# A change to a kernel

A Trainium2 kernel in Tile. Each change is traced through the code before it is run; then its result is given, and at the end why.

## The inputs

From the reference program:

~~~python
D_MODEL = 1024
BATCH = 1
SEQ = 256
DEPTH = 2
D_MIX = D_MODEL
HEAD_DIM = 64
N_Q_HEADS = 8
N_KV_HEADS = 2
GQA_GROUP = N_Q_HEADS // N_KV_HEADS
D_ATTN = N_Q_HEADS * HEAD_DIM
D_KV = N_KV_HEADS * HEAD_DIM
WINDOW = 128
ATT_BLOCK = 128
N_BUCKETS = 32
MAX_DISTANCE = 128
D_CONV = D_MIX // 4
CONV_WIDTH = 3
D_SGU = D_MIX // 4
SGU_GROUPS = 4
SGU_GROUP_DIM = D_SGU // SGU_GROUPS
SGU_CHUNK = 128
IN_SPLITS = (D_ATTN, D_KV, D_KV, D_CONV, D_CONV, D_CONV, D_SGU, D_SGU)
D_IN = D_ATTN + 2 * D_KV + 3 * D_CONV + 2 * D_SGU
PEER_HEADS = 8
PEER_TOPK = 16
N_KEYS = 128
N_EXPERTS = N_KEYS * N_KEYS
PEER_QDIM = 256
PEER_HALF = PEER_QDIM // 2
PEER_TOKEN_BLOCK = 128
EPS = 1e-6
NEG_INF = -1e30
kernel_name = "hybrid_conv_swa_sgu_peer_adaln"
_drawn_inputs = setup_inputs
def setup_inputs(seed: int = 0) -> dict:
    key = jax.random.key(seed)
    ks = jax.random.split(key, 20)
    f32 = jnp.float32
    nrm = lambda k, shape, s: jax.random.normal(k, shape, f32) * s
    return {
        "x": nrm(ks[0], (BATCH, SEQ, D_MODEL), 1.0),
        "c": nrm(ks[1], (BATCH, D_MODEL), 1.0),
        "rel_bias": nrm(ks[2], (N_BUCKETS, N_Q_HEADS), 0.5),
        "w_ada": nrm(ks[3], (DEPTH, D_MODEL, 6 * D_MODEL), 0.5 * D_MODEL ** -0.5),
        "b_ada": nrm(ks[4], (DEPTH, 6 * D_MODEL), 0.02),
        "norm1_g": 1.0 + nrm(ks[5], (DEPTH, D_MODEL), 0.02),
        "norm2_g": 1.0 + nrm(ks[6], (DEPTH, D_MODEL), 0.02),
        "w_in": nrm(ks[7], (DEPTH, D_MODEL, D_IN), D_MODEL ** -0.5),
        "q_norm_g": 1.0 + nrm(ks[8], (DEPTH, HEAD_DIM), 0.02),
        "k_norm_g": 1.0 + nrm(ks[9], (DEPTH, HEAD_DIM), 0.02),
        "attn_sink": nrm(ks[10], (DEPTH, N_Q_HEADS), 0.5),
        "conv_w": nrm(ks[11], (DEPTH, CONV_WIDTH, D_CONV), CONV_WIDTH ** -0.5),
        "sgu_w": nrm(ks[12], (DEPTH, SGU_GROUPS, SGU_CHUNK, SGU_CHUNK), SGU_CHUNK ** -0.5),
        "sgu_b": 1.0 + nrm(ks[13], (DEPTH, SGU_GROUPS, SGU_CHUNK), 0.02),
        "out_norm_g": 1.0 + nrm(ks[14], (DEPTH, D_MIX), 0.02),
        "w_out": nrm(ks[15], (DEPTH, D_MIX, D_MODEL), D_MIX ** -0.5),
        "peer_wq": nrm(ks[16], (DEPTH, D_MODEL, PEER_HEADS * PEER_QDIM), D_MODEL ** -0.5),
        "peer_sub_keys": nrm(ks[17], (DEPTH, PEER_HEADS, 2, N_KEYS, PEER_HALF), PEER_HALF ** -0.5),
        "peer_down": nrm(ks[18], (DEPTH, N_EXPERTS, D_MODEL), D_MODEL ** -0.5),
        "peer_up": nrm(ks[19], (DEPTH, N_EXPERTS, D_MODEL), 0.5 * PEER_HEADS ** -0.5),
    }
def setup_inputs(seed=0):
    import zlib
    import numpy as np
    out = dict(_drawn_inputs(seed))
    spreads = {}
    factors = {'norm1_g': 5.384,
     'norm2_g': 8.0,
     'q_norm_g': 8.0,
     'k_norm_g': 8.0,
     'attn_sink': 8.0,
     'sgu_b': 8.0,
     'out_norm_g': 6.218}
    for name, (base, spread) in spreads.items():
        noise = np.random.default_rng([zlib.crc32(name.encode()), seed]).standard_normal(out[name].shape)
        drawn = base * np.exp(spread * noise) if base else spread * noise
        out[name] = __import__('jax').numpy.asarray(drawn.astype(out[name].dtype))
    for name, factor in factors.items():
        out[name] = (out[name] * factor).astype(out[name].dtype)
    return out
~~~

## The kernel

This version passes the check below. Parts that the changes do not touch are left out, as marked.

~~~python
from collections import deque
from contextlib import ExitStack
import concourse.bass as bass
import concourse.tile as tile
from concourse import mybir
from concourse._compat import with_exitstack
from concourse.masks import make_identity
F32 = mybir.dt.float32
F32R = mybir.dt.float32r
F16 = mybir.dt.float16
U32 = mybir.dt.uint32
AF = mybir.ActivationFunctionType
OP = mybir.AluOpType
AX = mybir.AxisListType
P = 128
DEPTH = 2
S = 256
DC = 8
D = 1024
# ... lines 20 to 22 left out
V_ADA, V_N1, V_N2, V_OG, V_SINK, V_CONV, V_QG, V_KG, NVEC = 0, 48, 56, 64, 72, 80, 86, 87, 88
SH1, SC1, G1, SH2, SC2, G2 = (8 * i for i in range(6))
NP = 64
RAW = 7
AHEAD = 300
GROUPS = ("q0", "q1", "kv", "sv", "cc", "ch", "cb", "su")
IN_ORDER = ('q0', 'q1', 'kv', 'sv', 'cc', 'ch', 'cb', 'su')
WHOLE_IN = ((0, 1, 2, 3, 4, 5, 6, 7, 8, 9, 10, 11, 12, 13, 14, 15), (0, 1))
WHOLE_PQ = (0, 1)
WHOLE_OUT = ((4, 5), ())
OUT_ORDER = ((4, 5, 1, 0, 2, 6, 7, 3), (4, 5, 0, 3, 2, 1, 6, 7))
PLAN0 = ((5, 'qk_sums'), (7, 'k_norm lg01'), (8, 'exp sm01'), (9, 'v_tok lg00 sm00'), (10, 'lg10 lg11'), (11, 'pt01 pt00 cz'), (12, 'sm11 inv0 sm10 sg'), (13, 'pt10 pt11 pv0 inv1 ao0'), (14, 'cy as0 gs4 pv1 an0'), (15, 'gn4 mix'), (16, 'ao1 as1 sqrt'), (18, 'an1'), (19, 'gs6'), (20, 'gn6'))
# ... lines 35 to 54 stand in the diff
FILL = 1.5
FILL_DOWN = (2.2, 2.1)
EARLY = (112, 116, 96, 100, 64, 68)
SUMS_AT = 5
def token_sets(n):
    out, off = [], 0
    for m in (64, 32, 16, 8):
        if n & m:
            out.append((off, m))
            off += m
    assert off == n and len(out) <= 3
    return out
@with_exitstack
def hybrid_trunk(ctx: ExitStack, tc: tile.TileContext, x_in, c_in, vec_in, w_ada, w_in, w_out, w_pq,
                 keys, down, down_rows, up, rel_bias, sgu_w, sgu_b, out):
    nc = tc.nc
    consts = ctx.enter_context(tc.tile_pool(name="consts", bufs=1))
    stream = ctx.enter_context(tc.tile_pool(name="stream", bufs=1))
    work = ctx.enter_context(tc.tile_pool(name="work", bufs=1))
    psum = ctx.enter_context(tc.tile_pool(name="psum", bufs=1, space=bass.MemoryType.PSUM))
    dram = ctx.enter_context(tc.tile_pool(name="dram", bufs=1, space=bass.MemoryType.DRAM))
# ... lines 76 to 84 left out
    nc.vector.scalar_tensor_tensor(centre, bdiag, -1.0 / 64, ident, op0=OP.mult, op1=OP.add)
# ... lines 86 to 88 left out
    iota2 = consts.tile([P, P, 2], F16, name="iota2")
    nc.gpsimd.iota(iota2, pattern=[[1, P], [0, 2]], base=0, channel_multiplier=0,
                   allow_small_or_imprecise_dtypes=True)
    iota16 = consts.tile([P, 16, 16], F16, name="iota16")
    nc.gpsimd.iota(iota16, pattern=[[1, 16], [0, 16]], base=0, channel_multiplier=0,
                   allow_small_or_imprecise_dtypes=True)
    vec = consts.tile([P, DEPTH, NVEC], F32, name="vec")
# ... lines 96 to 98 left out
    picks = consts.tile([P, S // 4, 2, 4], F16, name="picks")
    parts = consts.tile([P, 2, S], F32, name="parts")
    chosen = consts.tile([P, 2, P], F32, name="chosen")
    pairs = consts.tile([P, 2, S - min(DENSE)], F32, name="pairs")
    fold = [consts.tile([P, S - t], F32, name=f"fold{n}") for n, t in enumerate(DENSE)]
    for n, t in enumerate(DENSE):
# ... lines 105 to 108 left out
    def region(at, *shape):
        n = 1
        for s in shape:
            n *= s
        v = flat[:, at:at + n]
        if len(shape) == 2:
            v = v.rearrange("p (a b) -> p a b", b=shape[1])
        elif len(shape) == 3:
            v = v.rearrange("p (a b c) -> p a b c", b=shape[1], c=shape[2])
        return v
# ... lines 119 to 131 left out
    R_YS = region(37 * S, DC, S)
    R_BIAS = region(45 * S, 8, S)
    R_SW = region(53 * S, 4, P)
    R_SB = region(55 * S, 2, P)
    R_L0 = region(64 * S, 8, P)
    R_L1 = region(68 * S, 8, S)
    R_PT = region(76 * S, 6, 4 * P)
    R_VN = region(88 * S, 2, 256)
    R_MX = region(92 * S, 2, S)
    R_H = region(37 * S, DC, S)
    R_QT = region(64 * S, 16, S)
# ... lines 143 to 149 stand in the diff
    R_CAND = region(96 * S, 8, 80)
    R_OH = region(104 * S, 4, S).rearrange("p a b -> p (a b)").bitcast(F16).rearrange(
        "p (h i k) -> p h i k", h=8, i=16)
    R_TE = region(64 * S, 16, S).rearrange("p a b -> p (a b)").bitcast(F16).rearrange(
        "p (b h j i k) -> p b h j i k", b=2, h=8, j=2, i=16)
    R_TS = region(112 * S, 2, 8 * 32)
    R_TI = region(114 * S, 2, 8 * 32)
    R_SCR = region(116 * S, 2, 256)
    R_PK = region(118 * S, 10, P)
    jobs = deque()
    ready = deque()
    raws = {}
    cact = region(123 * S, 4, S).rearrange("p a b -> p (a b)")
    nc.sync.dma_start(cact, bass.AP(tensor=c_in.tensor, offset=c_in.offset, ap=[[0, P], [1, D]]))
    nc.sync.dma_start(X, x_in)
    nc.scalar.activation(cact, cact, AF.Silu)
    class Src:
        credit = 0.0
        loaded = 0
        cast = 0
        seq = []
# ... lines 171 to 176 stand in the diff
            kind, src, raw = Src.seq[Src.loaded]
            if kind == "aside":
                raw = stream.tile([P, D], F32, name="aside", tag=("hi", "lo")[Src.aside % 2], bufs=3)
                Src.aside += 1
            elif kind != "early":
                raw = stream.tile([P, D], F32, name="raw", tag="raw", bufs=RAW)
            if kind == "second":
                Src.later.append((Src.loaded, raw, src))
            else:
                nc.sync.dma_start(raw, src)
            raws[Src.loaded] = raw
            Src.loaded += 1
    fills = deque(), deque()
    def run_fill(budget):
        Src.credit = min(budget, Src.credit + budget)
        while (fills[0] or fills[1]) and Src.credit > 0:
# ... lines 193 to 204 stand in the diff
            nc.vector.tensor_add(m, m, vec[:, layer, V_ADA + lo:V_ADA + lo + n])
            if lo // 8 in (SC1 // 8, SC2 // 8):
# ... lines 207 to 213 stand in the diff
        k = Src.cast
        if k >= len(Src.seq):
            return False
        dma_ahead(k + 1)
        while Src.later and Src.ring[Src.later[0][0]] <= Src.ring[k + 1] - 1 + RAW - QUEUE_LAG:
            nc.scalar.dma_start(*Src.later.pop(0)[1:])
        kind, _, arg = Src.seq[k]
        raw = raws.pop(k)
        Src.cast += 1
        if kind == "aside":
            Src.asides.append((k, lambda: ada_chunk(arg[0], arg[1], raw)))
        elif kind == "ada":
            ada_chunk(arg[0], arg[1], raw)
        elif kind in ("whole", "early", "second"):
            ready.append((raw, None))
        else:
            hi = stream.tile([P, D], F32R, name="hi", tag="hi", bufs=3)
            lo = stream.tile([P, D], F32R, name="lo", tag="lo", bufs=3)
            def low():
                if arg is None:
                    nc.vector.tensor_sub(lo, raw, hi.bitcast(F32))
                else:
                    nc.vector.scalar_tensor_tensor(lo, raw, arg, hi.bitcast(F32), op0=OP.mult,
                                                   op1=OP.subtract)
            with tc.high_priority(offset=AHEAD):
                if arg is None:
                    nc.scalar.copy(hi, raw)
                else:
                    nc.scalar.activation(hi, raw, AF.Copy, scale=arg)
                if late is None:
                    low()
                else:
                    late.append(low)
            ready.append((hi, lo))
        load_more(k)
        return True
    def run_aside(least=4):
        if Src.asides and Src.asides[0][0] <= Src.cast - least:
            Src.asides.popleft()[1]()
    def run_late(late):
        while late:
            late.pop(0)()
    def next_chunk(ahead=2, late=None):
        while len(ready) < 1 + ahead and cast_step(late):
            pass
        return ready.popleft()
    mods = [consts.tile([P, 48], F32, name=f"mod{i}") for i in range(DEPTH)]
    def ada(layer, groups, kind="ada"):
        return [(kind, w_ada[layer, p], (layer, p)) for g in groups for p in range(8 * g, 8 * g + 8)]
    def mix(a, b, first=0, last=None):
        last = len(a) if last is None else last
        o, used = list(a[:first]), 0
        for n, t in enumerate(a[first:]):
            o.append(t)
            want = min(len(b), len(b) * (n + 1) // max(1, last - first))
            o += b[used:want]
            used = want
        return o + b[used:]
    def mats(src, layer, n, kind="mat"):
        return [(kind, src[layer, p], None) for p in range(n)]
    seq = []
    for layer in range(DEPTH):
        body = [("whole" if n in WHOLE_IN[layer] else "mat", w_in[layer, n], None) for n in range(16)]
        tail = [("whole" if k in WHOLE_OUT[layer] else "mat", w_out[layer, k], vec[:, layer, V_OG + k:V_OG + k + 1])
                for k in OUT_ORDER[layer]]
        if layer == 0:
            first = []
            for d in range(DC):
                first += [("ada", w_ada[0, o + d], (0, o + d)) for o in (SC1, SH1)]
            head = [("early", b[1], region(at * S, 4, S).rearrange("p a b -> p (a b)"))
                    for b, at in zip(body, EARLY)]
# ... lines 285 to 302 stand in the diff
        Src.ring.append(Src.ring[-1] + was if Src.ring else 0)
        was = t[0] not in ("early", "aside")
    Src.ring.append(Src.ring[-1] + was)
    dma_ahead(RAW)
    def products(dst, w, cols, k, start, stop, **kw):
        hi, lo = w
        if lo is None:
            nc.tensor.matmul(dst, hi[:, cols], k[0], start=start, stop=stop, **kw)
            return
        nc.tensor.matmul(dst, hi[:, cols], k[0], start=start, stop=False, **kw)
        nc.tensor.matmul(dst, lo[:, cols], k[0], start=False, stop=False, **kw)
        nc.tensor.matmul(dst, hi[:, cols], k[1], start=False, stop=stop, **kw)
    def part(w, whole, d):
        return (whole[:, d, :],) if w[1] is None else (hh[:, 0, d, :S], hh[:, 1, d, :S])
# ... lines 317 to 320 left out
    def bank(tag, bufs):
        return psum.tile([P, 512], F32, name=tag, tag=tag, bufs=bufs)
# ... lines 323 to 332 left out
        nc.scalar.activation(spare, after, func, scale=0.0, bias=eps)
    def updates(acc, mod, g):
        return [lambda d=d: nc.vector.scalar_tensor_tensor(
            X[:, d, :], acc[d // 2][:, (d % 2) * S:(d % 2 + 1) * S], mod[:, g + d:g + d + 1], X[:, d, :],
            op0=OP.mult, op1=OP.add) for d in range(DC)]
# ... lines 338 to 341 left out
    def inv_rms(ss):
        r = work.tile([P, 2], F32, name="rn", tag="rn", bufs=2)
        rstd(r, ss[:, :2], D)
        return spread(r)[:, :S]
    def scaled(dst, mod, sc, sh, rs, d):
        nc.vector.scalar_tensor_tensor(R_H[:, d, :], X[:, d, :], mod[:, sc + d:sc + d + 1], rs,
                                       op0=OP.mult, op1=OP.mult)
        nc.scalar.activation(dst, R_H[:, d, :], AF.Identity, bias=mod[:, sh + d:sh + d + 1])
    def first_norm():
# ... lines 351 to 357 left out
        scaled(R_HF[:, 0, :], mods[0], SC1, SH1, rs, 0)
        return [lambda d=d: (cast_step(), cast_step(), scaled(R_HF[:, d, :], mods[0], SC1, SH1, rs, d)) if d else None
                for d in range(DC)]
    def bridge(layer, sc, sh, update, late):
        mod = mods[layer]
# ... lines 363 to 379 left out
        for d in range(DC):
            nc.scalar.activation(R_U[:, d, :S], X[:, d, :], AF.Copy, scale=mod[:, sc + d:sc + d + 1])
# ... lines 382 to 392 left out
        r = work.tile([P, 2], F32, name="rn", tag="rn", bufs=2)
        rstd(r, ss[:, :2], D)
# ... lines 395 to 398 left out
        shift = work.tile([P, 2], F32, name="shift", tag="shift", bufs=2)
# ... lines 400 to 431 left out
    def first_chunks(ps, steps):
        n = 2 * len(ps)
        w = [next_chunk(ahead=0) for _ in range(n)]
        for d in range(DC):
            steps[d]()
# ... lines 437 to 439 left out
    def tables(layer, after=None):
        if after is not None:
# ... lines 442 to 448 left out
    def tables_rest(layer):
        nc.gpsimd.affine_select(R_SW, R_SW, pattern=[[0, 4], [1, P]], compare_op=OP.is_ge, fill=0.0,
                                base=0, channel_multiplier=-1)
        nc.gpsimd.memset(R_Z[:, :, 0:2], 0.0)
        qg = work.tile([P, 1], F32, name="qg", tag="qg", bufs=1)
        nc.vector.tensor_scalar(qg, vec[:, layer, V_QG:V_QG + 1], 0.125, None, op0=OP.mult)
# ... lines 455 to 460 left out
    def mixing(layer, qg, update=None, late=None):
        mod = mods[layer]
        def first_q(y, shift):
            b = work.tile([P, 2], F32, name="sq", tag="sq", bufs=1)
            nc.vector.tensor_scalar(b, shift, qg, None, op0=OP.mult)
# ... lines 466 to 468 left out
        def evac(n, ps):
            pair = GROUPS.index(IN_ORDER[n])
            if pair < 2:
                nc.scalar.activation(R_P[:, 2 * pair:2 * pair + 2, :].rearrange("p a b -> p (a b)"), ps,
                                     AF.Copy, scale=qg)
                nc.scalar.activation(R_SQ[:, 2 * pair:2 * pair + 2, :].rearrange("p a b -> p (a b)"), ps,
                                     AF.Square)
            else:
                nc.scalar.activation(R_P[:, 2 * pair:2 * pair + 2, :].rearrange("p a b -> p (a b)"), ps,
                                     AF.Copy)
                if pair == 2:
                    nc.scalar.activation(R_SQ[:, 4, :], ps[:, :S], AF.Square)
        rq = work.tile([P, 20], F32, name="rq", tag="rq", bufs=1)
        def qk_sums():
            ss = bank("g", 2)
            for b in range(2):
                for c in range(5):
                    at = (b * 4 + c) * 2 if c < 4 else 16 + 2 * b
                    nc.tensor.matmul(ss[:, at:at + 2], R_SQ[:, c, b * P:(b + 1) * P], bdiag[:, 0:128:64],
                                     start=True, stop=True)
            rstd(rq, ss[:, :20], 64)
        def k_norm():
# ... lines 491 to 496 left out
            nc.vector.scalar_tensor_tensor(R_KN[:, 0, :], R_P[:, 4, :], vec[:, layer, V_KG:V_KG + 1],
                                           ps[:, :S], op0=OP.mult, op1=OP.mult)
# ... lines 499 to 504 left out
        ms = [work.tile([P, 4, 8], F32, name=f"m{b}", tag=f"m{b}", bufs=1) for b in range(2)]
        sink = vec[:, layer, V_SINK:V_SINK + 8]
        def logits(b, kv):
# ... lines 508 to 510 left out
            for c0 in range(0, 4, per):
# ... lines 512 to 516 left out
                for c in range(c0, c0 + per):
                    h, at = 4 * kv + c, (b * 4 + c) * 2 + kv
                    nc.vector.scalar_tensor_tensor(ls[b][:, h, :], ps[:, (c - c0) * w:(c - c0 + 1) * w],
                                                   rq[:, at:at + 1], R_BIAS[:, h, S - w:],
                                                   op0=OP.mult, op1=OP.add)
        def softmax(b, kv):
# ... lines 523 to 525 left out
            nc.vector.tensor_scalar(m[:, 1, hs], m[:, 0, hs], -1.0, None, op0=OP.mult)
            nc.vector.tensor_sub(m[:, 2, hs], sink[:, hs], m[:, 0, hs])
            for h in range(4 * kv, 4 * kv + 4):
                nc.scalar.activation(ls[b][:, h, :], ls[b][:, h, :], AF.Exp, bias=m[:, 1, h:h + 1],
                                     accum_out=m[:, 3, h:h + 1])
# ... lines 531 to 533 left out
        def p_trans(b, kv):
            for sb in range(b + 1):
# ... lines 536 to 539 left out
                at = kv if b == 0 else 2 + 2 * sb + kv
                nc.scalar.copy(R_PT[:, at, :], ps)
        pvs = {}
        def pv(b, kv):
# ... lines 544 to 546 left out
            for sb in range(b + 1):
                at = kv if b == 0 else 2 + 2 * sb + kv
                nc.tensor.matmul(pvs[b][rows, :], R_VT[:, sb, rows], R_PT[:, at, :], start=(sb == 0),
# ... lines 550 to 564 left out
        def attn_sums(b):
# ... lines 566 to 569 left out
            r = work.tile([P, 1], F32, name="ra", tag="ra", bufs=2)
            rstd(r, ps[:, 0:1], 512)
            return r
        def whole_norm(chunks, t, r):
            for c in chunks:
                nc.vector.scalar_tensor_tensor(R_M[:, c, t], R_Y[:, c, t], vec[:, layer, V_OG + c:V_OG + c + 1],
                                               r, op0=OP.mult, op1=OP.mult)
# ... lines 577 to 590 left out
        def sgu_norm():
            ps = bank("g", 2)
            for b in range(2):
                for c in range(2):
                    at = (2 * b + c) * P
                    nc.tensor.matmul(ps[:, at:at + P], R_P[:, 6 + c, b * P:(b + 1) * P], centre,
                                     start=True, stop=True)
            st = work.tile([P, 8], F32, name="st", tag="st", bufs=1)
# ... lines 599 to 604 left out
        def sgu_mix():
            ps = bank("g", 2)
            for c in range(2):
                for b in range(2):
                    at = (2 * c + b) * P
                    for g in range(2):
                        rows = slice(64 * g, 64 * g + 64)
                        nc.tensor.matmul(ps[rows, at:at + P],
# ... lines 613 to 618 left out
        def conv_z():
            nc.vector.tensor_mul(R_Z[:, :, 2:], R_P[:, 8:10, :], R_P[:, 10:12, :])
            for c in range(2):
                wv = lambda j: vec[:, layer, V_CONV + 3 * c + j:V_CONV + 3 * c + j + 1]
                nc.vector.tensor_scalar(R_CV[:, c, :], R_Z[:, c, 0:S], wv(0), None, op0=OP.mult)
                for j in (1, 2):
                    nc.vector.scalar_tensor_tensor(R_CV[:, c, :], R_Z[:, c, j:j + S], wv(j), R_CV[:, c, :],
                                                   op0=OP.mult, op1=OP.add)
        def conv_y():
            nc.vector.tensor_mul(R_Y[:, 4:6, :], R_CV, R_P[:, 12:14, :])
        def group_sums(a):
# ... lines 630 to 635 left out
            r = work.tile([P, 2], F32, name="rg", tag="rg", bufs=2)
# ... lines 637 to 647 left out
        bufs = {}
        def chunk(n):
            if n % 2 == 0:
                bufs[n // 2] = bank("ch", 2)
            chunk_mm(bufs[n // 2][:, (n % 2) * S:(n % 2 + 1) * S], next_chunk())
# ... lines 653 to 655 left out
        tasks = {
            "qk_sums": qk_sums, "v_tok": v_tok, "k_norm": k_norm, "sg": sgu_norm, "mix": sgu_mix,
# ... lines 658 to 672 left out
        plan = {at: names.split() for at, names in (PLAN0, PLAN1)[layer]}
        def run_tasks(at):
            for name in plan.get(at, ()):
# ... lines 676 to 678 left out
            pss = [bank("ch", 2) if n < 2 else bank("acc", 4) for n in range(first // 2)]
            first_chunks(pss, first_norm())
            qg = tables(0, R_HF[:, 4, 0:1])()
            for n, ps in enumerate(pss):
                evac(n, ps)
        else:
            first = 4
            outputs, second_pair = bridge(layer, SC1, SH1, update, late)
            ps = bank("acc", 4)
            second_pair(ps)
            first_q(*outputs())
# ... lines 690 to 696 stand in the diff
                    evac(n // 2, bufs[n // 2])
            run_tasks(n)
        run_tasks(16)
        acc = [bank("acc", 4) for _ in range(4)]
        late = []
# ... lines 702 to 707 stand in the diff
                manual.enter_context(tc.manual_schedule())
                w = next_chunk()
                cast_step()
                cast_step(late)
            for d in range(DC):
                products(acc[d // 2][:, (d % 2) * S:(d % 2 + 1) * S], w, slice(d * P, (d + 1) * P),
                         part(w, R_M, k), n == 0 and d % 2 == 0, n == 7, skip_group_check=True)
            if n < 7:
                run_tasks(17 + n)
        return updates(acc, mod, G1), late
    known = []
    def retrieval(layer, update, late):
        known.clear()
        T = DENSE[layer]
# ... lines 722 to 730 left out
            for s, v, ix, scr in items:
                nc.vector.max_index(out=ix[:, 8:], in_max=v[:, 8:], in_values=scr)
        def top_keys(b, hps):
            top16([(R_S[:, b, hp, :], R_TS[:, b, hp * 16:(hp + 1) * 16],
                    R_TI[:, b, hp * 16:(hp + 1) * 16].bitcast(U32), R_SCR[:, hp % 2, :P]) for hp in hps])
        best = R_PK[:, 0, :]
        pos = R_PK[:, 1, :]
        rank = R_PK[:, 2, :].bitcast(F16).rearrange("p (j n) -> p j n", j=2)
        tmp = R_PK[:, 3:6, :]
        sel = R_PK[:, 6:9, :]
        red = R_PK[:, 9, :]
# ... lines 742 to 748 stand in the diff
            ts = R_TS[:, b].rearrange("p (h j k) -> p h j k", h=8, j=2)
            nc.vector.tensor_tensor(R_CAND[:, :, 0:16], ts[:, :, 0, 0:1].to_broadcast([P, 8, 16]),
                                    ts[:, :, 1, :], op=OP.add)
            nc.vector.tensor_tensor(R_CAND[:, :, 16:72].rearrange("p h (i k) -> p h i k", i=7),
                                    ts[:, :, 0, 1:8][:, :, :, None].to_broadcast([P, 8, 7, 8]),
                                    ts[:, :, 1, 0:8][:, :, None, :].to_broadcast([P, 8, 7, 8]), op=OP.add)
            nc.vector.tensor_tensor(R_CAND[:, :, 72:80], ts[:, :, 0, 8:16],
                                    ts[:, :, 1, 0:1].to_broadcast([P, 8, 8]), op=OP.add)
        def top_cand(hs):
            top16([(R_CAND[:, h, :], best[:, h * 16:(h + 1) * 16], pos[:, h * 16:(h + 1) * 16].bitcast(U32),
                    R_SCR[:, h % 2, h // 2 % 2 * P:h // 2 % 2 * P + 80]) for h in hs])
        def ranks():
# ... lines 761 to 769 left out
            nc.vector.tensor_scalar(g, p, 15.5, -8.0, op0=OP.is_gt, op1=OP.mult)
            nc.vector.scalar_tensor_tensor(u, u, 1.0, g, op0=OP.add, op1=OP.mult)
            nc.vector.tensor_add(u, u, p)
            nc.vector.tensor_scalar(rank[:, 1], u, 0.0, None, op0=OP.max)
        def match(j):
            r = rank[:, j].rearrange("p (h k) -> p h k", h=8)
            nc.vector.tensor_tensor(R_OH, r[:, :, None, :].to_broadcast([P, 8, 16, 16]),
                                    iota16[:, None, :, :].to_broadcast([P, 8, 16, 16]), op=OP.is_equal)
        def times(b, j):
            index = R_TE[:, 1, :, j] if b else narrowed[:, :, j, :, None].to_broadcast([P, 8, 16, 16])
            nc.vector.tensor_tensor(R_OH, R_OH, index, op=OP.mult)
        def total(j):
# ... lines 782 to 792 stand in the diff
        def choose():
            nc.vector.scalar_tensor_tensor(chosen[:, 0, :], sel[:, 1, :], float(P), sel[:, 0, :], op0=OP.mult,
                                           op1=OP.add)
            nc.vector.tensor_copy(chosen[:, 1, :], sel[:, 2, :])
        def to_picks(b):
            ps = bank("g", 2)
            for j in range(3):
                nc.tensor.transpose(ps[:, j * P:(j + 1) * P], sel[:, j, :], ident)
            t = slice(b * P, (b + 1) * P)
            at = picks[:, b * P // 4:(b + 1) * P // 4]
            g = ps[:, 2 * P:3 * P]
            high = tmp[:, 0, :].bitcast(F16)[:, :P]
            nc.scalar.activation(high, g, AF.Copy, scale=GATE_SCALE)
            nc.scalar.copy(parts[:, 0, t], high)
            nc.scalar.copy(at[:, :, 1, :], ps[:, P:2 * P].rearrange("p (g t) -> p g t", t=4))
            nc.vector.tensor_copy(at[:, :, 0, :], ps[:, 0:P].rearrange("p (g t) -> p g t", t=4))
            nc.vector.scalar_tensor_tensor(parts[:, 1, t], g, GATE_SCALE, high,
                                           op0=OP.mult, op1=OP.subtract)
        def scores(pair):
            ps = bank("g", 2)
            for b in range(2):
                for j in range(2):
                    hp = 2 * pair + j
                    at = (2 * b + j) * P
                    nc.tensor.matmul(ps[:, at:at + P], R_QT[:, hp, b * P:(b + 1) * P],
                                     R_KEYS[:, hp, :], start=True, stop=True)
            nc.scalar.copy(R_S[:, :, 2 * pair:2 * pair + 2, :].rearrange("p b h n -> p b (h n)"),
                           ps.rearrange("p (b n) -> p b n", b=2))
            for b in range(2):
                fills[b].append((2.45, lambda b=b: top_keys(b, (2 * pair, 2 * pair + 1))))
        outputs, second_pair = bridge(layer, SC2, SH2, update, late)
        ps = bank("acc", 4)
        second_pair(ps)
        y, shift = outputs()
        for i in range(2):
            nc.scalar.activation(R_QT[:, i, :], y[:, i, :], AF.Identity, bias=shift[:, i:i + 1])
        nc.gpsimd.dma_start(x_dram, X.rearrange("p a b -> p (a b)"))
        shifts = mods[layer][:, SH2:SH2 + DC]
        preload(AF.Gelu, R_H[:, DC - 1, 0:1])
# ... lines 832 to 838 stand in the diff
                    chunk_mm(ps[:, j * S:(j + 1) * S], next_chunk())
                    run_fill(FILL)
            nc.scalar.copy(R_QT[:, 2 * pair:2 * pair + 2, :].rearrange("p a b -> p (a b)"), ps)
# ... lines 842 to 847 stand in the diff
                    for h in range(8):
# ... lines 849 to 863 stand in the diff
        return rest
    def experts(layer, rest):
        T = DENSE[layer]
        TS = S - T
        SETS = token_sets(TS)
        NG = T // 4
        acts = flat[:, :P * T].rearrange("p (i t) -> p i t", t=T)
        R_WHERE, R_DOTS = (region(127 * S, 2, TS)[:, n, :] for n in range(2))
        onehots = {}
        spots = work.tile([P, 4, D], F32, name="spots", tag="hh", bufs=1)
# ... lines 874 to 881 stand in the diff
        def release(row):
            if not any(row is r for r in retired):
                free.append(row)
        def dot_rows():
            for half in range(2):
                ps = bank("g", 2)
                for d in range(4):
                    nc.tensor.transpose(ps[:TS, d * P:(d + 1) * P], R_HX[:, 4 * half + d, T:], ident)
                nc.scalar.copy(R_DROW[:TS, half * 512:(half + 1) * 512], ps[:TS, :])
        def dot_spread(s):
            off, n = SETS[s]
            for h in range(P // n):
                nc.gpsimd.dma_start(R_DX[s][h * n:(h + 1) * n, :], R_DROW[off:off + n, :])
        def spread_picks(s):
            off, n = SETS[s]
# ... lines 897 to 899 left out
        def where(s):
            off, n = SETS[s]
            nc.vector.tensor_scalar(R_WHERE[:, off:off + n].bitcast(U32), pairs[:, 0, off:off + n],
                                    float(layer * P * P), None, op0=OP.add)
        def fetch():
            while free and len(held) < min(2 * TS, known_to[0]):
                n = len(held)
                k = n % TS
                held[n] = free.popleft()
                nc.gpsimd.indirect_dma_start(
                    out=held[n], out_offset=None, in_=rows if n >= TS else down_rows[:, :],
                    in_offset=bass.IndirectOffsetOnAxis(ap=R_WHERE[:, k:k + 1].bitcast(U32), axis=0))
        def which(k):
            s = [off <= k < off + n for off, n in SETS].index(True)
            return s, k == SETS[s][0]
        def dot(k):
            row = held[k]
            nc.vector.scalar_tensor_tensor(row, row, 1.0, R_DX[which(k)[0]], op0=OP.mult, op1=OP.mult,
                                           accum_out=R_DOTS[:, k:k + 1])
            release(row)
            fetch()
# ... lines 921 to 923 left out
        def add_row(k):
            row, w = held[TS + k], R_DOTS[:, k:k + 1]
            s, first = which(k)
            if first:
                nc.vector.tensor_scalar(R_SUM[s], row, w, None, op0=OP.mult)
            else:
                nc.vector.scalar_tensor_tensor(R_SUM[s], row, w, R_SUM[s], op0=OP.mult, op1=OP.add)
            free.append(row)
            fetch()
# ... lines 933 to 938 left out
        def factors(g):
# ... lines 940 to 944 left out
            for i in range(2):
                nc.scalar.activation(og[0][:, 0, i, :], oh[:, 0, i, :], AF.Copy,
                                     scale=parts[:, 0, t + i:t + i + 1])
                nc.scalar.activation(og[1][:, 0, i, :], oh[:, 0, i, :], AF.Copy,
                                     scale=parts[:, 1, t + i:t + i + 1])
                nc.scalar.activation(og[0][:, 1, i, :], oh[:, 1, i, :], AF.Copy,
                                     scale=parts[:, 0, t + 2 + i:t + 3 + i])
                nc.scalar.activation(og[1][:, 1, i, :], oh[:, 1, i, :], AF.Copy,
                                     scale=parts[:, 1, t + 2 + i:t + 3 + i])
            onehots[g] = on, og
        def gate_mm(g):
            on, og = onehots.pop(g)
# ... lines 957 to 963 left out
        def gate_use(g, ps, done):
            v = ps.rearrange("p (t i) -> p i t", t=4)
            a = acts[:, :, 4 * g:4 * g + 4]
            if done < 128:
                nc.scalar.activation(a[:, done:], v[:, done:], AF.Copy, scale=1.0 / GATE_SCALE)
            if done:
                nc.vector.scalar_tensor_tensor(a[:, :done], a[:, :done], 1.0 / GATE_SCALE, v[:, :done],
                                               op0=OP.mult, op1=OP.mult)
        def gelu(pair, ps, tdone):
            i = 2 * pair
# ... lines 974 to 976 left out
            if tdone:
                tmp = region(120 * S + pair % 2 * 2 * T, 2, T)
# ... lines 979 to 981 left out
        def act_use(pair, tmp, tdone):
            if tmp is not None:
                i = 2 * pair
# ... lines 985 to 987 left out
        def combine(layer, late, dotted):
            qg = None
            jobs = [(0, k) for k in range(dotted, TS)] + [(1, k) for k in range(TS)]
# ... lines 991 to 996 left out
            def folds(d):
                for s, (off, n) in enumerate(SETS):
                    at = (d % 2) * S + T + off
                    nc.tensor.matmul(acc[d // 2][:, at:at + n], R_SUM[s][:, d * P:(d + 1) * P], fold[layer][:, off:off + n],
                                     start=False, stop=True, skip_group_check=True)
            free.extend(SLOTS_UP)
            fetch()
            for i in range(128):
                u = next_chunk()[0]
                while added < min(len(jobs), -(-len(jobs) * (i - F_FIRST + 1) // (F_LAST - F_FIRST))):
                    kind, k = jobs[added]
                    (add_row if kind else dot)(k)
                    added += 1
                    if not kind and k == TS - 1:
                        dot_acts(dotted, TS)
                run_aside()
                if i == 126:
                    while Src.asides:
                        run_aside(1)
                if i == 127 and layer + 1 < DEPTH:
                    cast_step()
                    cast_step(late)
                if i >= 128 - HELD:
                    last.append((i, u))
# ... lines 1021 to 1023 left out
                if i == 120 and layer + 1 < DEPTH:
# ... lines 1025 to 1027 left out
                if i == 56 * S // T + 4 and layer + 1 < DEPTH:
                    others = tables(layer + 1)
                if i == 124 and layer + 1 < DEPTH:
# ... lines 1031 to 1037 left out
            return updates(acc, mods[layer], G2), qg
        manual.enter_context(tc.manual_schedule())
        begin = None
        dotted = 0
        due = 0.0
# ... lines 1043 to 1049 left out
        pend = deque()
        start = None
        for i in range(128):
            pair, j = divmod(i, 2)
# ... lines 1054 to 1056 left out
            while waiting:
                g, gp = waiting.pop(0)
                gate_use(g, gp, 2 * pair)
                gdone = g + 1
            if j == 1:
                tdone = 4 * gdone
                pend.append((pair, gelu(pair, ps, tdone), tdone))
                if len(pend) > 1:
                    act_use(*pend.popleft())
            while compared:
                factors(compared.pop(0))
            if make and made < NG:
                compare(made)
                compared.append(made)
# ... lines 1071 to 1078 left out
            if start is None:
                run_fill(FILL_DOWN[layer] if begin is None else FILL_DOWN[layer] - 1.2 * DOT_SLOW)
            if known:
                known_at.append((i + PICKS_LAG, known.pop()))
                if begin is None:
                    begin = i
                    spread_picks(0)
            while known_at and known_at[0][0] <= i:
                known_at.pop(0)[1]()
                shown += 1
            if start is None and shown == 2:
                start = i + 1
                for g in range(2):
                    compare(g)
                    compared.append(g)
# ... lines 1094 to 1101 stand in the diff
                    waiting.append((sent, gate_mm(sent)))
                    sent += 1
                    make = True
            if not retired and begin is not None and len(fills[0]) <= RETIRE:
# ... lines 1106 to 1111 stand in the diff
                    known_to[0] = SETS[0][1]
                    fetch()
                for s in range(1, len(SETS)):
                    if i == begin + SETS_LAG[s]:
                        spread_picks(s)
                        dot_spread(s)
                if i == begin + SETS_KNOWN:
                    for s in range(1, len(SETS)):
                        where(s)
                    known_to[0] = 2 * TS
                    free.append(R_DROW)
# ... lines 1123 to 1132 stand in the diff
                    if dotted == TS:
                        dot_acts(0, TS)
            if start is not None and i % 4 == 3:
                run_aside()
        while pend:
            act_use(*pend.popleft())
        while waiting:
            g, gp = waiting.pop(0)
            gate_use(g, gp, 128)
        assert made == sent == NG
        if dotted < TS:
            dot_acts(0, dotted)
        late = []
        update, qg = combine(layer, late, dotted)
        return update, late, qg
    def split_halves():
        return work.tile([P, 2, DC, S], F32R, name="hh", tag="hh", bufs=1)
    manual = ExitStack()
    update, late, qg = None, None, None
    for layer in range(DEPTH):
# ... lines 1153 to 1156 left out
    for d in range(DC):
        update[d]()
        if d in OUT_AT:
            at = max([0] + [n + 1 for n in OUT_AT if n < d])
            nc.sync.dma_start(out[:, at:d + 1, :], X[:, at:d + 1, :])
# ... lines 1162 to 1167 left out
def kernel(**inputs):
# ... lines 1169 to 1173 left out
    L = DEPTH
# ... lines 1175 to 1181 left out
    groups = dict(zip(GROUPS, (q_perm[:256], q_perm[256:], np.arange(512, 768), sv, cc, ch, cb, su)))
    in_perm = np.concatenate([groups[g] for g in IN_ORDER])
    def tiles(w):
        k, n = w.shape[1:]
        return np.ascontiguousarray(
            w.reshape(L, DC, P, n // P, P).transpose(0, 3, 2, 1, 4)).reshape(L, n // P, P, D)
# ... lines 1188 to 1200 left out
    arrays = {
# ... lines 1202 to 1204 left out
        "w_ada": a["w_ada"].transpose(0, 2, 1).reshape(L, 48, P, D),
        "w_in": tiles(a["w_in"][:, :, in_perm]),
        "w_out": a["w_out"][:, out_perm, :].reshape(L, DC, P, D),
        "w_pq": tiles(a["peer_wq"]),
        "keys": a["peer_sub_keys"].transpose(0, 4, 1, 2, 3).reshape(L, P, 16, P),
        "down": a["peer_down"].reshape(L, P, P, DC, P).transpose(0, 2, 4, 3, 1).reshape(L, P, P, D),
        "down_rows": a["peer_down"].reshape(L, P, P, D).transpose(0, 2, 1, 3).reshape(L * P * P, D),
        "up": a["peer_up"].reshape(L, P, P, D).transpose(0, 2, 1, 3),
# ... lines 1213 to 1218 left out
    args = [nc.dram_tensor(k, v.shape, mybir.dt.from_np(v.dtype), kind="ExternalInput").ap()
            for k, v in arrays.items()]
    args.append(nc.dram_tensor("out_t", (P, DC, S), F32, kind="ExternalOutput").ap())
# ... lines 1222 to 1225 left out
    return np.ascontiguousarray(y.transpose(1, 0, 2).reshape(D, S).T)[None]
~~~

## The check

Each version is built for the chip and then run in the instruction-level simulator with its race detector on. The run must end, and the outputs must be finite and agree with the reference within bounds. A version can fail by a data race, a semaphore race, a deadlock, NaN or inf, wrong values, a read of memory that it has not written, or a refusal by the build. The simulator fills memory that was never written with NaN and refuses most reads of bytes that still belong to an earlier tile. Tile gives a tile its slot at its first write; tiles of one tag take their slots in the order in which the code first writes them, while other ready work may be reordered; a deadlock over slots is found when the kernel is built.

## Change 1, to the kernel above

~~~diff
--- before.py
+++ after.py
@@ -35,20 +35,23 @@
 PLAN1 = ((5, 'qk_sums k_norm'), (6, 'v_tok'), (7, 'lg10 exp'), (8, 'lg01 lg00 sm00'), (10, 'lg11'), (11, 'sm01 cz'), (12, 'sg'), (13, 'pt00 pt01 sm10 pv0'), (14, 'inv0 ao0 cy pt10'), (15, 'sm11 pt11 inv1 gs4 pv1 as0 ao1 gn4 mix'), (16, 'as1 an0'), (17, 'an1 sqrt'), (20, 'gs6 gn6'))
 G_LAST = 124
 OUT_AT = (3, 5, 6, 7)
-DENSE = (168, 160)
+DENSE = (160, 160)
 QUEUE_LAG = 4
 PICKS_LAG = 2
 WHERE_LAG = 4
 SETS_LAG = (0, 6, 11)
 SETS_KNOWN = 17
 D_FIRST = 8
-DOT_SLOW = 0.2
-DOT_RATE = (0.8, 0.92)
+DOT_SLOW = 0.3
+DOT_RATE = (0.9, 0.92)
 RETIRE = 9
-AHEAD_AT = (8, 12, 16, 36, 40, 44, 48, 52, 56, 60)
-PASSING = (36, 40, 44, 48, 52, 56, 60)
+AHEAD_AT = (8, 12, 16, 36, 40, 44, 48, 52, 56, 60, 64, 68, 100, 28, 32)
+KEPT = 100
+POOL_AT = ((0, 4), (104, 108))
+FLUSH = 6
 AHEAD_FIRST = 4
-ASIDES_AT = ((16, 18, 19, 20, 22) + tuple(range(46, 127, 5)), (16, 17, 18, 19, 20, 21, 60, 72))
+ASIDES_AT = ((20,) * 6 + (60, 72), ())
+ASIDES_UP = (4, 60)
 F_FIRST = 4
 F_LAST = 124
 HELD = 2
@@ -143,7 +146,7 @@
     R_ON = [region(at * S, D).bitcast(F16).rearrange("p (k c) -> p k c", k=4) for at in (112, 116)]
     assert max(DENSE) * P <= 88 * S
     R_HX = region(88 * S, DC, S)
-    SLOTS_OPEN = [region(at * S, D) for at in (96, 100, 104)]
+    SLOTS_OPEN = [region(at * S, D) for at in (96, 104)]
     SLOTS_UP = [region(at * S, D) for at in (88, 92, 112, 116)]
     R_S = region(20 * S, 2, 16, P)
     R_KEYS = region(96 * S, 16, P)
@@ -171,6 +174,8 @@
         later = []
         aside = 0
         asides = deque()
+        limits = []
+        starts = []
         ring = []
     def dma_ahead(upto):
         while Src.loaded < min(upto, len(Src.seq)):
@@ -193,12 +198,36 @@
             cost, fn = (fills[1] or fills[0]).popleft()
             fn()
             Src.credit -= cost
+    def pool_ada(layer, groups, buffers, shared=0):
+        jobs = [8 * g + p for g in groups for p in range(8)]
+        bufs = [region(at * S, D) for at in buffers]
+        def load(n):
+            if n < len(jobs):
+                nc.gpsimd.dma_start(bufs[n % len(bufs)], w_ada[layer, jobs[n]])
+        def step(n):
+            if n == 0:
+                for m in range(len(bufs)):
+                    load(m)
+            raw, col = bufs[n % len(bufs)], jobs[n]
+            if n % 2 < shared:
+                nc.vector.scalar_tensor_tensor(raw, raw, 1.0, cact, op0=OP.mult, op1=OP.mult,
+                                               accum_out=mods[layer][:, col:col + 1])
+            else:
+                nc.gpsimd.tensor_tensor(raw, raw, cact, op=OP.mult)
+                nc.scalar.activation(raw, raw, AF.Copy, accum_out=mods[layer][:, col:col + 1])
+            load(n + len(bufs))
+        def finish():
+            for g in groups:
+                ada_end(layer, 8 * g + 7, 8)
+        return [lambda n=n: step(n) for n in range(len(jobs))], finish
     def ada_chunk(layer, col, raw):
         nc.vector.scalar_tensor_tensor(raw, raw, 1.0, cact, op0=OP.mult, op1=OP.mult,
                                             accum_out=mods[layer][:, col:col + 1])
         n = 8
         if layer == 0 and col < G1:
             n = 1
+        ada_end(layer, col, n)
+    def ada_end(layer, col, n):
         if (col + 1) % n == 0:
             lo = col + 1 - n
             m = mods[layer][:, lo:lo + n]
@@ -207,7 +236,7 @@
                 at = lo % 8 + (V_N1 if lo // 8 == SC1 // 8 else V_N2)
                 nc.vector.scalar_tensor_tensor(m, m, 1.0, vec[:, layer, at:at + n], op0=OP.add, op1=OP.mult)
     def load_more(k):
-        while Src.loaded < len(Src.seq) and (Src.ring[Src.loaded + 1] == Src.ring[Src.loaded]
+        while Src.loaded < min([len(Src.seq)] + Src.limits) and (Src.ring[Src.loaded + 1] == Src.ring[Src.loaded]
                                              or Src.ring[Src.loaded] <= Src.ring[k + 1] + RAW - 2):
             dma_ahead(Src.loaded + 1)
     def cast_step(late=None):
@@ -285,18 +314,18 @@
             n = len(head)
             body = head + body[n:]
             body = first[:2] + body[:n] + first[2:] + mix(body[n:], ada(0, [2, 3, 4]))
-            body += mix(tail[:6], ada(0, [5])) + tail[6:]
-        else:
             body += tail
         seq += body + [("whole" if n in WHOLE_PQ else "mat", w_pq[layer, n], None) for n in range(16)]
         dn, un = ([t if n % 2 else ("second", *t[1:]) for n, t in enumerate(mats(w, layer, 128, "whole"))]
                   for w in (down, up))
         for n, at in enumerate(AHEAD_AT):
             dn[AHEAD_FIRST + n] = ("early", dn[AHEAD_FIRST + n][1], region(at * S, D))
-        aside = ada(1, [0, 1, 2, 3, 4] if layer + 1 < DEPTH else [5], "aside")
+        aside = ada(0, [5], "aside") + ada(1, [2], "aside")
         for n, at in reversed(tuple(enumerate(ASIDES_AT[layer]))):
             dn.insert(at, aside[n])
-        un = mix(un, aside[len(ASIDES_AT[layer]):], 4, 100)
+        if layer + 1 < DEPTH:
+            un = mix(un, aside[len(ASIDES_AT[layer]):], *ASIDES_UP)
+        Src.starts.append(len(seq))
         seq += dn + un
     Src.seq = seq
     for t in seq:
@@ -690,7 +719,10 @@
             manual.close()
             evac(1, ps)
         other_form(layer)
+        steps, finish = pool_ada(1, [3, 4], POOL_AT[1], 1) if layer else ([], None)
         for n in range(2, 16):
+            for step in steps[len(steps) * (n - 2) // 14:len(steps) * (n - 1) // 14]:
+                step()
             if n >= first:
                 chunk(n)
                 if n % 2 == 1:
@@ -702,6 +734,8 @@
         for n, k in enumerate(OUT_ORDER[layer]):
             if n == 4:
                 nc.gpsimd.dma_start(R_KEYS, keys[layer])
+                if finish is not None:
+                    finish()
             if n < 7:
                 w = next_chunk()
             else:
@@ -742,7 +776,7 @@
         def expand(b, h):
             t = R_TI[:, b, h * 32:(h + 1) * 32].bitcast(U32).rearrange("p (j i) -> p j i", j=2)
             nc.gpsimd.tensor_copy(R_TE[:, b, h], t[:, :, :, None].to_broadcast([P, 2, 16, 16]))
-        narrowed = R_TE[:, 0, 0].rearrange("p j i k -> p (j i k)")[:, :256].rearrange("p (h j i) -> p h j i", h=8, j=2)
+        narrowed = region(99 * S, P).bitcast(F16).rearrange("p (h j i) -> p h j i", h=8, j=2)
         def narrow():
             nc.vector.tensor_copy(narrowed.rearrange("p h j i -> p (h j i)"), R_TI[:, 0].bitcast(U32))
         def cand(b):
@@ -782,11 +816,13 @@
             for n in (8, 4, 2):
                 nc.vector.tensor_add(R_OH[:, :, :n], R_OH[:, :, :n], R_OH[:, :, n:2 * n])
             nc.vector.tensor_add(sel[:, j, :].rearrange("p (h k) -> p h k", h=8), R_OH[:, :, 0], R_OH[:, :, 1])
-        def gate():
+        def exponents():
             bv = best.rearrange("p (h k) -> p h k", h=8)
             g = sel[:, 2, :].rearrange("p (h k) -> p h k", h=8)
             nc.vector.tensor_sub(g, bv, bv[:, :, 0:1].to_broadcast([P, 8, 16]))
             nc.scalar.activation(sel[:, 2, :], sel[:, 2, :], AF.Exp)
+        def gate():
+            g = sel[:, 2, :].rearrange("p (h k) -> p h k", h=8)
             nc.vector.tensor_reduce(red[:, :8], g, op=OP.add, axis=AX.X)
             nc.vector.reciprocal(red[:, :8], red[:, :8])
             nc.vector.tensor_mul(g, g, red[:, :8][:, :, None].to_broadcast([P, 8, 16]))
@@ -832,7 +868,13 @@
         manual.close()
         for d in range(DC):
             nc.scalar.activation(R_HX[:, d, :], R_H[:, d, :], AF.Identity, bias=shifts[:, d:d + 1])
+        Src.limits = [Src.starts[layer] + AHEAD_FIRST + n for n in (10, 13)]
+        steps, finish = pool_ada(1, [0, 1] if layer == 0 else [5], POOL_AT[0])
         for pair in range(1, 8):
+            for step in steps[len(steps) * (pair - 1) // 7:len(steps) * pair // 7]:
+                step()
+            if pair == 7:
+                finish()
             if pair > 1:
                 ps = bank("ch", 2)
                 for j in range(2):
@@ -842,6 +884,7 @@
             scores(pair - 1)
         def rest():
             scores(7)
+            Src.limits.pop(0)
             for b in (1, 0):
                 fill = fills[b]
                 if b == 1:
@@ -849,15 +892,18 @@
                         fill.append((0.0, lambda h=h: expand(1, h)))
                 else:
                     fill.append((0.3, narrow))
+                if b == 1:
+                    fill.append((0.0, lambda: Src.limits.clear()))
                 fill.append((0.95, lambda b=b: cand(b)))
                 for h in (0, 4):
                     fill.append((3.8, lambda h=h: top_cand(range(h, h + 4))))
+                fill.append((0.3, exponents))
                 fill.append((2.0, ranks))
                 for j in range(2):
                     fill.append((1.2, lambda j=j: match(j)))
                     fill.append((1.2 if b else 2.2, lambda b=b, j=j: times(b, j)))
                     fill.append((1.6, lambda j=j: total(j)))
-                fill.append((1.0, gate))
+                fill.append((0.7, gate))
                 if b == 1:
                     fill.append((0.2, choose))
                 fill.append((0.5, lambda b=b: known.append(lambda: to_picks(b))))
@@ -874,8 +920,8 @@
         R_DX = R_SUM = [spots[:, n, :] for n in range(len(SETS))]
         R_DROW = spots[:, 3, :]
         beyond = [region(at * S, D) for at in (80, 84) if at * S >= P * T]
-        passing = [region(at * S, D) for at in PASSING]
-        free = deque([spots[:, n, :] for n in range(len(SETS), 3)] + [region(108 * S, D)] + beyond + passing)
+        passing = []
+        free = deque([spots[:, n, :] for n in range(len(SETS), 3)] + [region(108 * S, D)] + beyond)
         held = {}
         known_to = [0]
         retired = []
@@ -1094,8 +1140,8 @@
                 made = 2
                 sent = 0
                 free.extend(SLOTS_OPEN)
-            elif start is not None and i >= start + 4:
-                want = min(NG, -(-NG * (i - 3 - start) // (G_LAST - 4 - start)))
+            elif start is not None and i >= start + FLUSH:
+                want = min(NG, -(-NG * (i - FLUSH + 1 - start) // (G_LAST - FLUSH - start)))
                 if want < NG and i % 2:
                     want = sent
                 while sent < want and not waiting:
@@ -1106,6 +1152,13 @@
                 retired.extend(passing)
                 for row in [row for row in free if any(row is r for r in passing)]:
                     free.remove(row)
+            n = i - AHEAD_FIRST
+            if 0 <= n < len(AHEAD_AT) and AHEAD_AT[n] >= 28:
+                assert not retired
+                free.append(region(AHEAD_AT[n] * S, D))
+                if AHEAD_AT[n] != KEPT:
+                    passing.append(free[-1])
+                fetch()
             if begin is not None:
                 if i == begin + WHERE_LAG:
                     where(0)
@@ -1123,10 +1176,10 @@
                     fetch()
                 if i >= begin + D_FIRST:
                     due += DOT_SLOW if start is None else DOT_RATE[layer]
-                if start is not None and i < start + 4:
+                if start is not None and i < start + FLUSH:
                     left = [k for k in held if k >= dotted and any(held[k] is r for r in passing)]
-                    due = max(due, min(max(left) + 1, dotted + 3) if left else 0)
-                    assert not left or i < start + 3 or max(left) < due
+                    due = max(due, min(max(left) + 1, dotted + 2) if left else 0)
+                    assert not left or i < start + FLUSH - 1 or max(left) < due
                 while dotted < min(TS, int(due), len(held)):
                     dot(dotted)
                     dotted += 1
~~~

### Trace

1. Hunks in order.
   - Constants: `DENSE` (160, 160), new `AHEAD_AT` (15 regions), `KEPT`, `POOL_AT`, `FLUSH`, `ASIDES_AT`, `ASIDES_UP`.
   - `SLOTS_OPEN` loses region 100.
   - `Src` gains `limits` and `starts`.
   - `pool_ada` is new: it loads through the gpsimd queue into regions 0 and 4, or 104 and 108. `ada_end` is split out of `ada_chunk`.
   - `load_more` is bounded by `Src.limits`.
   - The sequence builder loses two lines of an if/else and gets new asides and `starts`.
   - `mixing` runs pool steps between chunks and calls `finish()` at n == 4 of the output loop.
   - `narrowed` moves to region 99. `exponents` is split from `gate`.
   - `retrieval` sets limits and runs pool steps for pairs 1 to 7.
   - `experts`: `passing` is filled during the loop, and 4 becomes `FLUSH`.

2. Shapes at `DENSE` 160. `TS` = 96 = 64 + 32, so `SETS` has two entries and `SETS_LAG` is long enough. `acts` covers 128·160 = 20480 = 80·S columns, so `beyond` keeps both 80 and 84. `R_WHERE` and `R_DOTS` need 192 columns from 127·S, within 256. `pairs` is unchanged and `fold0` grows by 32 bytes. Layer 1 already ran at 160.

3. Does `narrowed` collide with anything? It occupies 99·S to 99.5·S. `R_CAND` ends at 98.5·S (8·80 = 640 columns). `R_KEYS` (96 to 104) is last read by `scores(7)`, which is emitted before the fills that hold `narrow`. `SLOTS_OPEN` offers region 96 only at `free.extend(SLOTS_OPEN)`, after `shown == 2`, when `times(0, j)` has been emitted. The place is clean.

4. Early regions 64, 68, 100, 28 and 32. `R_QT` is 64 to 80, and `R_S` for b = 1 is 28 to 36. Limits are `starts + 14` and `starts + 17`, so `load_more` stops before n = 10 (64) and n = 13 (28). `rest` pops the first after `scores(7)`; `Src.limits.clear()` stands behind all `top_keys(1, ...)` in `fills[1]`. `expand` is queued only for b = 1, that is 72 to 80, so 64 to 72 is free once `narrowed` has left it. For layer 0 these loads follow their last readers in the code.

5. Passing rows against `acts`. With `held` filled in the order of `free`, four other slots come first, so rows 4 to 15 sit in the freed early regions, 28 and 32 last. By the printed costs, `begin` falls near i = 12 and `start` near 36 in layer 0. At 0.3 a step about four dots precede `start`; then `dotted + 2` per trip reaches 16 near i = 40. `gelu` reaches column 7168 (region 28) only at pair 44/45. The count of `fills[0]` falls to `RETIRE` = 9 near i = 25, after the last early index 18, so `assert not retired` would hold. This estimate rests partly on left-out lines, but nothing printed contradicts it.

6. `pool_ada` operands. `nc.gpsimd.tensor_tensor` works on SBUF regions only, and the scalar `AF.Copy` writes its accumulator to `mods[layer][:, col:col+1]`. No PSUM operand reaches GpSimd, which the Trainium skill's PSUM page forbids. The slicing `len(steps) * (pair - 1) // 7` covers all 16 steps by pair 7, and the `// 14` slicing covers all 16 by n = 15. Layer 1 groups: 0 and 1 in `retrieval` of layer 0, 2 as asides, 3 and 4 in `mixing`, 5 in `retrieval` of layer 1. Layer 0 group 5 comes as the first eight asides. Each group has a producer. What regions 104 and 108 hold in `mixing` depends partly on left-out declarations.

7. The sequence builder, read by indentation. Before, the end of the branch was `body += mix(tail[:6], ada(0, [5])) + tail[6:]`, then `else:`, then `body += tail`. The diff deletes the first two lines and leaves `body += tail` as an unchanged context line. That line has the same indent as `n = len(head)` and `body = first[:2] + ...`, which lie inside `if layer == 0:`. With `else:` gone it belongs to that `if`. Is the line perhaps dedented by the diff? No removed and re-added line for it appears, and the hunk header's 18 old and 18 new lines match the printed lines.

8. Layer 0 trip: `body` = first and w_in chunks with ada groups 2 to 4, plus all eight `tail` chunks. This is correct. Layer 1 trip: `body` is the 16 w_in chunks, the `if` is skipped, and `tail` is built but never added. Then `seq += body + ` 16 w_pq chunks, and `seq += dn + un` adds 256 more. Layer 1 supplies 16 + 16 + 128 + 128 = 288 chunks.

9. Demand in layer 1: 16 in `mixing`, eight in `for n, k in enumerate(OUT_ORDER[layer])` through `w = next_chunk()` (the n == 7 branch calls it too), 16 in `retrieval`, 128 in the down loop, 128 in `combine`: 296 in all. Asides never enter `ready`, and layer 1 has none (`ASIDES_AT[1]` is empty and `un` is mixed only for layer 0). The deficit is exactly eight.

10. Consequence. From the output loop of layer 1 on, each request gets the chunk eight places later: w_pq 0 to 7 stand in for w_out, and so on. The code accepts both chunk forms in `products`, so tracing continues on wrong weights. Near the end, `for i in range(128): u = next_chunk()[0]` in `combine` asks for chunk 289 at i = 120. `cast_step` then meets `if k >= len(Src.seq): return False`, the loop `while len(ready) < 1 + ahead and cast_step(late)` ends, and `return ready.popleft()` acts on an empty deque and raises. An assertion on shifted early slots could stop tracing sooner, but that too is during the build.

11. Could a hidden line add the tail elsewhere? The hunk is contiguous through `seq += dn + un` and `Src.seq = seq`, so no left-out line lies between.

12. Weighing. The lost `tail` of layer 1 is certain on every schedule, and it stops the construction of the program before any simulation. The shifted weights would give wrong values, but no run is reached. The early regions and passing rows close on the printed lines. The forecast is a failed build, from an exhausted chunk queue in layer 1.

Verdict before the run: the build refuses it (chance of passing: 10 in 100).

### Result

The version was refused by the build.

~~~text
AssertionError: matmul: lhsT has dtype dt.float32r and rhs dt.float32; when either input is float32 or float32r both must have the same dtype (the compiler back end fails NEFF generation with NCC_IBIR034 "Mixing of 32-bit and non-32-bit Matmult inputs not supported"); tensor_copy one operand into a tile of the other's dtype
  line 1208, in hybrid_trunk: rest = retrieval(layer, update, late)
  line 859, in retrieval: outputs, second_pair = bridge(layer, SC2, SH2, update, late)
  line 419, in bridge: multiply(d)
  line 405, in multiply: nc.tensor.matmul(ps[j][:, :S + 1], w[j][:, d * P:(d + 1) * P], R_U[:, d, :], start=(d == 0),
~~~

## Trying a fix

Steps 7 to 9 found it: without its `tail`, layer 1 serves w_pq eight places early. `bridge` at line 859, expecting the whole float32 chunks of `WHOLE_PQ`, gets split `float32r` w_pq 8 and 9 against float32 `R_U` at line 405, before step 10's empty deque.

~~~diff
--- before.py
+++ after.py
@@ -315,5 +315,5 @@
             body = head + body[n:]
             body = first[:2] + body[:n] + first[2:] + mix(body[n:], ada(0, [2, 3, 4]))
-            body += tail
+        body += tail
         seq += body + [("whole" if n in WHOLE_PQ else "mat", w_pq[layer, n], None) for n in range(16)]
         dn, un = ([t if n % 2 else ("second", *t[1:]) for n, t in enumerate(mats(w, layer, 128, "whole"))]
~~~

With `body += tail` outside the `if`, both layers supply eight w_out chunks, so layer 1 has 296 for 296 requests and `bridge` meets w_pq 0 and 1 whole. Layer 0 keeps its order. The remaining risk is what the refusal hid: the early and pool regions against left-out declarations, `assert not retired`, and the passing rows, none of which has yet been run in layer 1. The printed lines close there, so a pass is likely. Chance of passing: 84 in 100.

The patched version passed the check.

The run confirms that the patch cures the fault: queuing `tail` for both layers is enough for the build and the simulated run to pass; it was not run on a chip. Nothing of the change is given up, and the printed lines show no other place to mend. That w_pq 8 and 9 are the chunks met at line 405 is likely, as it rests on left-out lines of `bridge`.

## Why change 1 failed

The rule that decides is the build's own: when either matmul input is float32 or float32r, both must have the same dtype. `WHOLE_PQ = (0, 1)` picks chunk forms by position, so order matters as much as count. Before the change, the `else:` gave layer 1 its own `body += tail`; that kept each chunk with the consumer that expects its form.

On a chip. The build refuses this version, so no program exists and nothing reaches a chip.

The trace in hindsight. The forecast of a failed build was right. Steps 7 to 9 decided it.

Step 10 is false in "so tracing continues on wrong weights": `products` tolerates both chunk forms, but `multiply` in `bridge` does not, and tracing ended in `retrieval`. So "chunk 289 at i = 120", correct as arithmetic, was never reached, and step 12's "an exhausted chunk queue in layer 1" is not what stopped the build.

Step 5 is false in "only at pair 44/45": 7168 / 160 = 44.8, so row 44, which is pair 22 at trips 44/45. The step also misses an earlier writer: `gate_use` writes `a[:, done:]`, which takes in every later row of `acts` and so the passing regions, and it can do so from the trip after `start + FLUSH`, near 43 by the step's own guess. The assert on `max(left)`, which the patched build met, puts the dots of the passing rows before that.

The `begin`, `start` and `RETIRE` trips in step 5 are guesses, and steps 5 and 6 rest partly on left-out lines. The patched version passed, so `assert not retired` held and no collision over the early, passing or pool regions was reported; the estimated trips themselves stay unconfirmed.

To carry over. When an if/else in a chunk-sequence builder is collapsed, check which branch the surviving line now belongs to and count queued chunks against requests per layer. Then follow the shifted order to the first consumer that needs a particular chunk form or dtype, since it can fail before the queue runs out.
